# A change to a kernel

A Trainium2 kernel in raw Bass. Each change is traced through the code before it is run; then its result is given, and at the end why.

## The inputs

From the reference program:

~~~python
D_MODEL = 1024
BATCH = 1
SEQ = 256
DEPTH = 2
DEC_BATCH = 1
DEC_SEQ = 1024
PAST_LEN = 256
GRID_W = 64
N_HEADS = 8
QK_NOPE = 64
QK_ROPE = 32
QK_DIM = QK_NOPE + QK_ROPE
V_HEAD = 64
Q_LORA = 384
KV_LORA = 256
CONV_CH = 512
CONV_K = 3
FNET_GROUPS = 4
N_EXPERTS = 16
EXPERT_FF = 512
CAPACITY_FACTOR = 2
ROPE_THETA = 10000.0
EPS = 1e-6
Q_BLOCK = 128
IN0_COLS = Q_LORA + KV_LORA + QK_ROPE + 3 * CONV_CH
MIX0_OUT = N_HEADS * V_HEAD + CONV_CH
kernel_name = 'hybrid_mla_shortconv_fnet_ec_diffusion_step'
_drawn_inputs = setup_inputs
def setup_inputs(seed: int = 0) -> dict:
    key = jax.random.key(seed)
    ks = iter(jax.random.split(key, 40))
    f32 = jnp.float32
    def nrm(shape, scale):
        return jax.random.normal(next(ks), shape, f32) * scale
    def gain(n):
        return 1.0 + 0.05 * jax.random.normal(next(ks), (n,), f32)
    inp = {}
    inp['x_prompt'] = nrm((BATCH, SEQ, D_MODEL), 1.0)
    inp['x_sample'] = nrm((DEC_BATCH, DEC_SEQ, D_MODEL), 1.0)
    inp['c'] = nrm((DEC_BATCH, D_MODEL), 1.0)
    inp['cache_c_kv_l0'] = nrm((DEC_BATCH, PAST_LEN, KV_LORA), 1.0)
    inp['cache_k_rope_l0'] = nrm((DEC_BATCH, PAST_LEN, QK_ROPE), 1.0)
    inp['c_ctx'] = nrm((D_MODEL,), 1.0)
    inp['norm1_l0'] = gain(D_MODEL)
    inp['norm2_l0'] = gain(D_MODEL)
    inp['w_mod_l0'] = nrm((D_MODEL, 6 * D_MODEL), D_MODEL ** -0.5)
    inp['b_mod_l0'] = nrm((6 * D_MODEL,), 0.02)
    inp['w_in_l0'] = nrm((D_MODEL, IN0_COLS), D_MODEL ** -0.5)
    inp['q_a_norm_l0'] = gain(Q_LORA)
    inp['w_q_up_l0'] = nrm((Q_LORA, N_HEADS * QK_DIM), Q_LORA ** -0.5)
    inp['q_norm_l0'] = gain(QK_DIM)
    inp['kv_a_norm_l0'] = gain(KV_LORA)
    inp['w_kv_up_l0'] = nrm((KV_LORA, N_HEADS * (QK_NOPE + V_HEAD)), KV_LORA ** -0.5)
    inp['k_norm_l0'] = gain(QK_DIM)
    inp['conv_w_l0'] = nrm((CONV_K, CONV_CH), CONV_K ** -0.5)
    inp['w_o_l0'] = nrm((MIX0_OUT, D_MODEL), MIX0_OUT ** -0.5)
    inp['w_router_l0'] = nrm((D_MODEL, N_EXPERTS), D_MODEL ** -0.5)
    inp['w_gate_l0'] = nrm((N_EXPERTS, D_MODEL, EXPERT_FF), D_MODEL ** -0.5)
    inp['w_up_l0'] = nrm((N_EXPERTS, D_MODEL, EXPERT_FF), D_MODEL ** -0.5)
    inp['w_down_l0'] = nrm((N_EXPERTS, EXPERT_FF, D_MODEL), EXPERT_FF ** -0.5)
    inp['norm1_l1'] = gain(D_MODEL)
    inp['norm2_l1'] = gain(D_MODEL)
    inp['w_mod_l1'] = nrm((D_MODEL, 6 * D_MODEL), D_MODEL ** -0.5)
    inp['b_mod_l1'] = nrm((6 * D_MODEL,), 0.02)
    inp['w_f_l1'] = nrm((D_MODEL, D_MODEL), D_MODEL ** -0.5)
    inp['w_router_l1'] = nrm((D_MODEL, N_EXPERTS), D_MODEL ** -0.5)
    inp['w_gate_l1'] = nrm((N_EXPERTS, D_MODEL, EXPERT_FF), D_MODEL ** -0.5)
    inp['w_up_l1'] = nrm((N_EXPERTS, D_MODEL, EXPERT_FF), D_MODEL ** -0.5)
    inp['w_down_l1'] = nrm((N_EXPERTS, EXPERT_FF, D_MODEL), EXPERT_FF ** -0.5)
    return inp
def setup_inputs(seed=0):
    import zlib
    import numpy as np
    out = dict(_drawn_inputs(seed))
    spreads = {}
    factors = {'cache_c_kv_l0': 3.856,
     'cache_k_rope_l0': 6.15,
     'q_a_norm_l0': 5.23,
     'q_norm_l0': 8.0,
     'k_norm_l0': 7.612,
     'b_mod_l1': 2.693,
     'norm1_l1': 2.677,
     'norm2_l1': 3.282}
    for name, (base, spread) in spreads.items():
        noise = np.random.default_rng([zlib.crc32(name.encode()), seed]).standard_normal(out[name].shape)
        drawn = base * np.exp(spread * noise) if base else spread * noise
        out[name] = __import__('jax').numpy.asarray(drawn.astype(out[name].dtype))
    for name, factor in factors.items():
        out[name] = (out[name] * factor).astype(out[name].dtype)
    return out
~~~

## The kernel

This version passes the check below. Parts that the changes do not touch are left out, as marked.

~~~python
from contextlib import ExitStack, contextmanager
import numpy as np
import concourse.bass as bass
from concourse import mybir
F32 = mybir.dt.float32
F32R = mybir.dt.float32r
U32 = mybir.dt.uint32
ALU = mybir.AluOpType
ACT = mybir.ActivationFunctionType
AX = mybir.AxisListType
P = 128
D = 1024
KD = D // P
# ... lines 14 to 16 left out
PT, ST, CT = SEQ // P, DEC // P, PAST // P
KEYT = NT + CT
HEADS, NOPE, ROPE, VH = 8, 64, 32, 64
QK = NOPE + ROPE
# ... lines 21 to 27 left out
CAP_S, CAP_P = 2 * DEC // NE, 2 * SEQ // NE
SLOTS = CAP_S + CAP_P
GROUPS = 4
GW = D // GROUPS
HG = GW // 2
# ... lines 33 to 37 left out
class Chain:
    def __init__(self, eng, sem):
        self.eng, self.sem, self.base, self.n = eng, sem, 0, 0
    def add(self, instruction):
        instruction.then_inc(self.sem, 1)
        self.n += 1
    def settle(self):
        self.eng.wait_ge(self.sem, self.base + self.n)
    def link(self, instruction):
        self.add(instruction)
        self.settle()
    @contextmanager
    def over(self, count, per):
        start = self.base + self.n
        with self.eng.Fori(0, count) as i:
            self.base, self.n = start + i * per, 0
            yield i
            assert self.n == per, f"{self.n} links in the loop, {per} said"
        self.base, self.n = start + count * per, 0
# ... lines 57 to 64 left out
def wait(eng, sem, value):
    if not isinstance(value, int) or value > 0:
        eng.wait_ge(sem, value)
def turns(eng, count, body, ch=None, per=0):
# ... lines 69 to 72 left out
class Stage:
# ... lines 74 to 82 left out
    def sb(self, name, shape, dt=F32):
        return self.stack.enter_context(self.nc.sbuf_tensor(f"{self.name}_{name}", shape, dt))
    def ps(self, name, banks=1):
        return self.stack.enter_context(self.nc.psum_tensor(f"{self.name}_{name}", [P, banks * BANK], F32))
    def sem(self, name):
        self.own.append(self.nc.alloc_semaphore(f"{self.name}_{name}"))
        return self.own[-1]
    def sems(self, name, n):
        return [self.sem(f"{name}{k}") for k in range(n)]
def four_banks(ps):
    return [ps[:, b * BANK:(b + 1) * BANK] for b in range(4)]
class Modulation:
    CH, NA, Q = 512, 2, 4
    def __init__(self, s, t, per, layer, first, end, banks, room=None):
        self.NB = len(room) if room else end - first
        self.t, self.per, self.layer, self.first, self.end = t, per, layer, first, end
# ... lines 99 to 106 left out
        self.tp, self.acc, self.total = banks[0], banks[1:1 + self.NA], banks[1 + self.NA]
        self.rows_in, self.w_in = s.sem("rows_in"), s.sems("w_mod_in", self.NB)
        self.turned, self.zeroed, self.gains_kept, self.silu_done = s.sem("turned"), s.sem("zeroed"), s.sem("gains_kept"), s.sem("silu_done")
        self.summed, self.moved, self.added, self.fetched = s.sems("summed", self.NB), s.sem("moved"), s.sem("added"), s.sem("fetched")
        self.biased, self.columns, self.rows_out = s.sem("biased"), s.sem("columns"), s.sem("rows_out")
# ... lines 112 to 135 left out
    def tensor_start(self, pe):
        tp, rows = self.tp, self.rows
# ... lines 138 to 254 left out
def projections(nc, t, per, w_in, w_lat_in, w_conv_in):
    TP = 4
    HALF = NT // 2 - 1
    with Stage(nc, "proj") as s:
# ... lines 259 to 285 left out
        tp = [s.ps(f"tp{b}") for b in range(2)]
# ... lines 287 to 291 left out
        x_in, rope_in = s.sems("x_in", 2), s.sem("rope_in")
        ms_ready, x_ready, h_ready = s.sem("ms_ready"), s.sem("x_ready"), s.sem("h_ready")
        tp_full, tp_free = s.sems("tp_full", 2), s.sems("tp_free", 2)
# ... lines 295 to 306 left out
        def tiles(eng, body, ch=None, per_turn=0):
# ... lines 308 to 325 left out
        with nc.Block() as block:
# ... lines 327 to 470 left out
            def _(act):
# ... lines 472 to 482 left out
                def keys_values(n, lp_use, rope_cols):
# ... lines 484 to 488 left out
                    act.activation(v_out[:].rearrange("p (h c) -> p h c", h=HEADS), kv[:, :, NOPE:NOPE + VH], ACT.Copy).then_inc(kv_kept, 1)
# ... lines 490 to 493 left out
                def root(n, sums, src, ready):
                    act.wait_ge(sums, n + 1)
                    act.activation(src[:, 1, :], src[:, 0, :], ACT.Sqrt, bias=eps[:], scale=1.0 / QK).then_inc(ready, 1)
                def queries_kept(n, use):
                    wait(act, q_stored, 16 * n)
                    for b in range(2):
                        act.wait_ge(tp_full[b], use + 1)
                        act.activation(q_out[:, b * BANK:(b + 1) * BANK], tp[b][0:QK, :], ACT.Copy).then_inc(tp_free[b], 1)
                def tile(n, i, u, more):
# ... lines 503 to 508 left out
                    act.activation(lrstd[:, 0:1], lms[:, 0:1], ACT.Sqrt, bias=eps[:], scale=1.0 / QL).then_inc(lms_ready, 1)
                    act.activation(lrstd[:, 1:2], lms[:, 1:2], ACT.Sqrt, bias=eps[:], scale=1.0 / KVL).then_inc(lms_ready, 1)
# ... lines 511 to 514 left out
                    act.activation(u_sb[:], cv[0][:], ACT.Copy).then_inc(u_kept, 1)
# ... lines 516 to 522 left out
                    act.activation(gate_b[:, :, bass.ts(n, P)], cv[0][:].rearrange("p (j c) -> p j c", j=CJ), ACT.Copy).then_inc(b_kept, 1)
# ... lines 524 to 534 left out
            def _(dve):
                ch = Chain(dve, v_chain)
                def normalise_x(n, u):
                    dve.wait_ge(ms_ready, n + 1)
                    ch.link(dve.reciprocal(rstd[:], rstd[:]))
                    dve.tensor_scalar(xh[:], x_t[u][:], rstd[:], None, ALU.mult).then_inc(x_ready, 1)
                def normalise_heads(src, dst, ms_, ready_in, n, gain, freed, ready):
                    dve.wait_ge(ready_in, n + 1)
                    ch.link(dve.reciprocal(ms_[:, 1, :], ms_[:, 1, :]))
                    first = dve.tensor_tensor(dst[:], src, ms_[:, 1, :].unsqueeze(2).broadcast_to([P, HEADS, QK]), ALU.mult)
                    if freed is None:
                        ch.link(first)
                    else:
                        first.then_inc(freed, 1)
# ... lines 549 to 557 left out
                    dve.tensor_tensor(pair[:, :, :, 0], turn[:, 0, :, :], turn[:, 1, :, :], ALU.subtract).then_inc(ready, 1)
                    dve.tensor_tensor(pair[:, :, :, 1], turn[:, 2, :, :], turn[:, 3, :, :], ALU.add).then_inc(ready, 1)
                def sums(sq, ready_in, n, out, ready):
                    dve.wait_ge(ready_in, n + 1)
                    dve.tensor_reduce(out[:, 0, :], sq[:], AX.X, ALU.add).then_inc(ready, 1)
                def modulate(n, i, u):
                    for b in range(2):
                        dve.wait_ge(tp_full[b], x_use(n) + 1)
                        cols = slice(4 * b, 4 * b + 4)
                        dve.tensor_tensor(h_t[u][:, cols, :], tp[b][:].rearrange("p (k c) -> p k c", k=4),
                                          per.scale1[:, i, cols].unsqueeze(2).broadcast_to([P, 4, P]), ALU.mult).then_inc(tp_free[b], 1)
                        dve.wait_ge(tp_free[b], x_use(n) + 1)
                        dve.tensor_tensor(h_t[u][:, cols, :], h_t[u][:, cols, :],
                                          per.shift1[:, i, cols].unsqueeze(2).broadcast_to([P, 4, P]), ALU.add).then_inc(h_ready, 1)
                def keys_kept(n, use):
                    wait(dve, k_stored, 16 * n)
                    for b in range(2):
                        dve.wait_ge(tp_full[b], use + 1)
                        dve.tensor_copy(k_out[:, b * BANK:(b + 1) * BANK], tp[b][0:QK, :]).then_inc(tp_free[b], 1)
                def tile(n, i, u, more):
# ... lines 578 to 580 left out
                    dve.scalar_tensor_tensor(out=lat[u][:, 0:QL], in0=lp[:, 0:QL], scalar=lrstd[:, 0:1], in1=lat_gain[:, 0:QL],
                                             op0=ALU.mult, op1=ALU.mult).then_inc(lat_ready, 1)
                    dve.scalar_tensor_tensor(out=lat[u][:, QL:QL + KVL], in0=lp[:, BANK:BANK + KVL], scalar=lrstd[:, 1:2],
                                             in1=lat_gain[:, QL:QL + KVL], op0=ALU.mult, op1=ALU.mult).then_inc(lat_ready, 1)
# ... lines 585 to 589 left out
                    dve.tensor_tensor(gated[:, :, bass.ts(n, P)], cv[1][:].rearrange("p (j c) -> p j c", j=CJ),
                                      u_sb[:].rearrange("p (j c) -> p j c", j=CJ), ALU.mult).then_inc(c_kept, 1)
# ... lines 592 to 601 left out
                def convolve(j):
# ... lines 603 to 611 left out
                    dve.tensor_tensor(gate_b[:, j, :], gate_b[:, j, :], taps[:], ALU.mult).then_inc(mixed, 1)
# ... lines 613 to 631 left out
def attention(nc, t, per, name, q_first, q_tiles, k_first, nk, rest_of_modulation=False):
    K = nk * P
    SCALE = float(QK) ** -0.5
    PAIRS = q_tiles // 2
    spans = [(lo, min(lo + BANK, K)) for lo in range(0, K, BANK)]
    with Stage(nc, name) as s:
# ... lines 638 to 643 left out
        total, inv = [s.sb(f"total{b}", [P, 1]) for b in range(2)], s.sb("inv", [P, 1])
# ... lines 645 to 647 left out
        keys_in, vals_in, q_in, o_out = s.sem("keys_in"), s.sem("vals_in"), s.sems("q_in", 2), s.sems("o_out", 2)
        s_full, neg_ready, p_ready, p_scaled = s.sem("s_full"), s.sem("neg_ready"), s.sem("p_ready"), s.sem("p_scaled")
        t_full, v_kept, a_kept = s.sem("t_full"), s.sem("v_kept"), s.sem("a_kept")
        o_full, o_kept, chain = s.sem("o_full"), s.sem("o_kept"), s.sem("chain")
        def tiles(eng, body, ch=None, per_turn=0):
# ... lines 653 to 668 left out
        with nc.Block() as block:
# ... lines 670 to 743 left out
            def _(act):
                def exp(n, h):
# ... lines 746 to 748 left out
                    act.activation(pr[b][:], sc[b][:, 0:K], ACT.Exp, bias=neg[b][:], scale=SCALE, accum_out=total[b][:]).then_inc(p_ready, 1)
                def tile(n, i, u, more):
                    for h in range(HEADS):
                        b = h % 2
                        if K > BANK:
                            act.wait_ge(t_full, HEADS * n + h + 1)
                            wait(act, o_full, count(n, h, 1))
                            act.activation(pr_t[b][:, BANK:K], sc[b][:, BANK:K], ACT.Copy).then_inc(a_kept, 1)
# ... lines 757 to 764 left out
                    act.activation(o_sb[u][:], o_ps[u][:], ACT.Copy).then_inc(o_kept, 1)
# ... lines 766 to 776 left out
            def _(dve):
                ch = Chain(dve, chain)
                def maximum(n, h):
# ... lines 780 to 783 left out
                    dve.tensor_scalar(neg[b][:], top[:], -SCALE, None, ALU.mult).then_inc(neg_ready, 1)
                def tile(n, i, u, more):
                    for h in range(HEADS):
# ... lines 787 to 789 left out
                        dve.tensor_scalar(pr[b][:], pr[b][:], inv[:], None, ALU.mult).then_inc(p_scaled, 1)
# ... lines 791 to 796 left out
                        dve.tensor_copy(pr_t[b][:, 0:min(K, BANK)], sc[b][:, 0:min(K, BANK)]).then_inc(v_kept, 1)
# ... lines 798 to 803 left out
def route(nc, t, per, layer, weights):
    first = layer == 0
    with Stage(nc, f"route{layer}") as s:
# ... lines 807 to 811 left out
        xh_t = [s.sb(f"xh_t{u}", [P, KD, P]) for u in range(2)]
        if first:
# ... lines 814 to 816 left out
            w_o, gate = (weights.gate[1], weights.up[1]), weights.down[1][:, 0:2, :]
# ... lines 818 to 820 left out
        ms, rt = [s.sb(f"ms{u}", [P, 1]) for u in range(2)], [s.sb(f"rt{u}", [P, 1]) for u in range(2)]
# ... lines 822 to 829 left out
        tp = [s.ps(f"tp{b}") for b in range(2)]
# ... lines 831 to 835 left out
        w_r_in, w_o_in, gate_in, a_in, x_in = s.sem("w_r_in"), s.sem("w_o_in"), s.sem("gate_in"), s.sems("a_in", 2), s.sems("x_in", 2)
        scaled, bias_full, bias_kept = s.sem("scaled"), s.sem("bias_full"), s.sem("bias_kept")
        full, gated, y_ready, y_out = s.sem("full"), s.sem("gated"), s.sem("y_ready"), s.sems("y_out", 2)
        ms_ready, xh_ready, xh_out = s.sem("ms_ready"), s.sem("xh_ready"), s.sems("xh_out", 2)
        tp_full, v_kept, a_kept = s.sem("tp_full"), s.sem("v_kept"), s.sem("a_kept")
        lg_full, lg_kept, lg_turned, shifted, raised = s.sem("lg_full"), s.sem("lg_kept"), s.sem("lg_turned"), s.sem("shifted"), s.sem("raised")
        logits_kept, aff_ready, wide_full, wide_kept = s.sem("logits_kept"), s.sem("aff_ready"), s.sem("wide_full"), s.sem("wide_kept")
        best_ready, cols_full, a_chain, chain = s.sem("best_ready"), s.sem("cols_full"), s.sem("a_chain"), s.sem("chain")
        def steps(eng, body, ch=None, per_turn=0):
# ... lines 845 to 855 left out
        def exists(n):
            return not isinstance(n, int) or 0 <= n < NT
        with nc.Block() as block:
            @block.sync
            def _(sp):
                sp.dma_start(w_r[:], t[f"w_router_l{layer}"].rearrange("(k p) e -> p k e", p=P)).then_inc(w_r_in, 16)
                if first:
# ... lines 863 to 865 left out
                    for c in range(2):
                        sp.dma_start(gate[:, c, :], t["mod_rows_l0"][c, 2 * D:3 * D].partition_broadcast(P)).then_inc(gate_in, 16)
                else:
                    sp.dma_start(x_all[:, 0:PT, :], t["x1"][0].rearrange("(n p) d -> p n d", p=P)).then_inc(x_in[0], 16)
                    sp.dma_start(x_all[:, PT:NT, :], t["x1"][1].rearrange("(n p) d -> p n d", p=P)).then_inc(x_in[1], 16)
# ... lines 871 to 877 left out
                def tile(n, i, u):
                    if first:
# ... lines 880 to 883 left out
                        sp.dma_start(x_t[u][:], t["x"][bass.ts(n, P), :]).then_inc(x_in[u], 16)
# ... lines 885 to 895 left out
                sp.wait_ge(ms_ready, NT)
# ... lines 897 to 908 left out
            def _(pe):
# ... lines 910 to 919 left out
                def turn(n, u):
                    if exists(n):
                        pe.wait_ge(xh_ready, n + 1)
                        for b, kept in ((0, v_kept), (1, a_kept)):
                            wait(pe, kept, n)
                            for j in range(4):
                                k = 4 * b + j
                                last = pe.transpose(tp[b][:, j * P:(j + 1) * P], xh[u][:, k * P:(k + 1) * P], per.ident[:])
                            last.then_inc(tp_full, 1)
                def router(n, u):
                    if exists(n):
                        pe.wait_ge(v_kept, n + 1)
                        pe.wait_ge(a_kept, n + 1)
                        wait(pe, lg_kept, n)
                        for k in range(KD):
                            last = pe.matmul(lg[0:NE, 0:P], w_rs[:, condition(n), k, :], xh_t[u][:, k, :], start=(k == 0), stop=(k == KD - 1))
                        last.then_inc(lg_full, 1)
# ... lines 937 to 948 left out
                if first:
# ... lines 950 to 968 left out
                for m, src in enumerate((at_f[1], best[1], at_f[0], best[0])):
                    cap = src.shape[1]
                    last = pe.transpose(tp[0][0:cap, m * NE:(m + 1) * NE], src[:], per.ident[0:NE, 0:NE])
                last.then_inc(cols_full, 1)
            @block.scalar
            def _(act):
                ch = Chain(act, a_chain)
                act.wait_ge(chain, 1)
                act.wait_ge(bias_full, 1)
                act.activation(bias[:], lg[0:NE, 0:2], ACT.Copy).then_inc(bias_kept, 1)
                act.wait_ge(bias_kept, 1)
                def turned_kept(n, u):
                    if exists(n):
                        act.wait_ge(tp_full, 2 * n + 2)
                        wait(act, lg_full, n - 1)
                        act.activation(xh_t[u][:, KD // 2:KD, :].rearrange("p k c -> p (k c)"), tp[1][:], ACT.Copy).then_inc(a_kept, 1)
                def logits_out(n):
                    if exists(n):
                        c = condition(n)
# ... lines 988 to 995 stand in the diff
                        elif isinstance(n, int) and n in (0, PT):
                            act.wait_ge(x_in[condition(n)], 16)
# ... lines 998 to 1003 stand in the diff
                act.wait_ge(shifted, 1)
                flat = logits[:].rearrange("p n e -> p (n e)")
                act.activation(flat, flat, ACT.Exp).then_inc(raised, 1)
                if mod:
                    mod.scalar(act)
            @block.vector
            def _(dve):
                ch = Chain(dve, chain)
                ch.link(dve.memset(eps[:], EPS))
                dve.wait_ge(w_r_in, 16)
                for c in range(2):
                    dve.tensor_tensor(w_rs[:, c, :, :], w_r[:], per.scale2[layer][:, c, :].unsqueeze(2).broadcast_to([P, KD, NE]),
                                      ALU.mult).then_inc(scaled, 1)
# ... lines 1017 to 1026 stand in the diff
                            wait(dve, y_out[u], 16 * i)
                            wait(dve, ms_ready, n - 1)
                            dve.tensor_tensor(y_t[u][:], acc[u], gate[:, condition(n), :], ALU.mult).then_inc(gated, 1)
                            dve.wait_ge(gated, n + 1)
                            dve.wait_ge(x_in[u], 16 * (i + 1))
                            dve.tensor_tensor(y_t[u][:], y_t[u][:], x_t[u][:], ALU.add).then_inc(y_ready, 1)
                        dve.wait_ge(ms_ready, n + 1)
                        ch.link(dve.reciprocal(rt[u][:], rt[u][:]))
# ... lines 1035 to 1040 stand in the diff
                dve.tensor_copy(logits[:].rearrange("p n e -> p (n e)"), wide[:, 0:NT * NE]).then_inc(logits_kept, 1)
                dve.wait_ge(logits_kept, 1)
                ch.link(dve.tensor_reduce(top[:], logits[:], AX.X, ALU.max))
                dve.tensor_tensor(logits[:], logits[:], top[:].unsqueeze(2).broadcast_to([P, NT, NE]), ALU.subtract).then_inc(shifted, 1)
                dve.wait_ge(raised, 1)
                ch.link(dve.tensor_reduce(den[:], logits[:], AX.X, ALU.add))
                ch.link(dve.reciprocal(den[:], den[:]))
                dve.tensor_tensor(logits[:], logits[:], den[:].unsqueeze(2).broadcast_to([P, NT, NE]), ALU.mult).then_inc(aff_ready, 1)
# ... lines 1049 to 1055 left out
                for c, lo, hi, cap in ((0, 0, SEQ, CAP_P), (1, SEQ, TOK, CAP_S)):
                    src = aff[:, lo:hi]
                    for r in range(cap // 8):
                        eight = slice(8 * r, 8 * r + 8)
                        ch.link(dve.max(best[c][:, eight], src))
                        ch.add(dve.max_index(at[c][:, eight], best[c][:, eight], src))
                        ch.add(dve.match_replace(left[:, 0:hi - lo], best[c][:, eight], src, -1.0))
                        ch.settle()
                        src = left[:, 0:hi - lo]
                    dve.tensor_copy(at_f[c][:], at[c][:]).then_inc(best_ready, 1)
                dve.wait_ge(cols_full, 1)
                dve.tensor_copy(per.at_s[:], tp[0][:, 0:NE])
                dve.tensor_copy(per.g_s[:], tp[0][:, NE:2 * NE])
                dve.tensor_copy(per.at_p[:], tp[0][0:CAP_P, 2 * NE:3 * NE])
                dve.tensor_copy(per.g_p[:], tp[0][0:CAP_P, 3 * NE:4 * NE])
                if mod:
                    mod.vector(dve)
class Weights:
    def __init__(self, s, t, layer):
        self.gate, self.up = ([s.sb(f"{m}{u}", [P, KD, FF]) for u in range(2)] for m in ("w_gate", "w_up"))
        self.down = [s.sb(f"w_down{u}", [P, KF, D]) for u in range(2)]
        self.gate_up_in, self.down_in = s.sems("gate_up_in", 2), s.sems("down_in", 2)
        self.gate_d, self.up_d = (t[f"{m}_l{layer}"].rearrange("e (k p) f -> p (e k) f", p=P) for m in ("w_gate", "w_up"))
        self.down_d = t[f"w_down_l{layer}"].rearrange("e (k p) d -> p (e k) d", p=P)
    def load_gate_up(self, eng, e, u):
        for w, src in ((self.gate, self.gate_d), (self.up, self.up_d)):
            eng.dma_start(w[u][:], src[:, bass.ts(e, KD), :]).then_inc(self.gate_up_in[u], 16)
    def load_down(self, eng, e, u):
        eng.dma_start(self.down[u][:], self.down_d[:, bass.ts(e, KF), :]).then_inc(self.down_in[u], 16)
    def load(self, eng, e, u):
        self.load_gate_up(eng, e, u)
        self.load_down(eng, e, u)
def experts(nc, t, per, layer, weights):
    groups = [(0, 3), (3, 6), (6, 8)]
    wg, wu, wd, wgu_in, wd_in = weights.gate, weights.up, weights.down, weights.gate_up_in, weights.down_in
    with Stage(nc, f"experts{layer}") as s:
        scale, shift, gate = (s.sb(m, [P, KD, SLOTS]) for m in ("scale", "shift", "gate"))
# ... lines 1093 to 1102 left out
        tp = [s.ps(f"tp{b}") for b in range(2)]
# ... lines 1104 to 1106 left out
        spread, g_ready, x_in = s.sem("spread"), s.sem("g_ready"), s.sems("x_in", 2)
        tp_full, tp_kept, h_ready = s.sem("tp_full"), s.sem("tp_kept"), s.sem("h_ready")
# ... lines 1109 to 1120 left out
        with nc.Block() as block:
# ... lines 1122 to 1131 left out
            def _(pool):
                def fetch(e):
                    if e >= 2:
                        pool.wait_ge(tp_full, 3 * (e - 1))
                    for dst, src, at in ((xs, 1, per.at_s), (xp, 0, per.at_p)):
                        pool.indirect_dma_start(dst[e % 2][:], None, t["xh"][src], bass.IndirectOffsetOnAxis(at[:, e:e + 1], 0)).then_inc(x_in[e % 2], 16)
                def affinities(e):
                    if e >= 2:
                        pool.wait_ge(to_kept, 4 * (e - 1))
                    for dst, src in ((g_s, per.g_s), (g_p, per.g_p)):
                        pool.tensor_copy(dst[e % 2][:], src[:, e:e + 1]).then_inc(g_ready, 1)
                def scatter(e):
# ... lines 1144 to 1146 left out
                    for dst, src, at in ((1, ys, per.at_s), (0, yp, per.at_p)):
                        pool.indirect_dma_start(t["x1"][dst], bass.IndirectOffsetOnAxis(at[:, e:e + 1], 0), src[e % 2][:], None,
                                                compute_op=ALU.add).then_inc(y_out, 16)
# ... lines 1150 to 1160 left out
            def _(pe):
                def turn_in(e, i, u, g):
                    lo, hi = groups[g]
                    if g == 0:
                        pe.wait_ge(x_in[u], 32 * (i + 1))
# ... lines 1166 to 1171 left out
                    last.then_inc(tp_full, 1)
                def up_part(e, i, u, between):
                    pe.wait_ge(wgu_in[u], 32 * (i + 1))
                    pe.wait_ge(h_ready, 3 * e + 3)
# ... lines 1176 to 1218 left out
            def _(act):
# ... lines 1220 to 1223 left out
                def rows_out(e, u, piece):
                    m, half = divmod(piece, 2)
                    rows, dst, g = ((CAP_S, ys, g_s), (CAP_P, yp, g_p))[m]
# ... lines 1227 to 1230 left out
                    act.activation(dst[u][:, half * BANK:(half + 1) * BANK], to[half][0:rows, :], ACT.Copy, scale=g[u][:]).then_inc(to_kept, 1)
# ... lines 1232 to 1242 left out
            def _(dve):
                for dst, src in ((scale, per.scale2[layer]), (shift, per.shift2[layer]), (gate, per.gate2[layer])):
                    for c, lo, hi in ((1, 0, CAP_S), (0, CAP_S, SLOTS)):
                        dve.tensor_copy(dst[:, :, lo:hi], src[:, c, :].unsqueeze(2).broadcast_to([P, KD, hi - lo])).then_inc(spread, 1)
                dve.wait_ge(spread, 6)
                def hidden(e, j):
                    dve.wait_ge(silu_ready, KF * e + j + 1)
                    dve.tensor_tensor(hid[:, j, :], act_sb[j % 2][:], gu[j % 2][:, SLOTS:2 * SLOTS], ALU.mult).then_inc(hid_ready, 1)
                def modulate(e, u, g):
                    lo, hi = groups[g]
                    dve.wait_ge(tp_full, 3 * e + g + 1)
                    dve.tensor_tensor(h_t[u][:, lo:hi, :], turn_bank(u, g)[:, 0:(hi - lo) * SLOTS].rearrange("p (k c) -> p k c", c=SLOTS),
                                      scale[:, lo:hi, :], ALU.mult).then_inc(tp_kept, 1)
                    dve.wait_ge(tp_kept, 3 * e + g + 1)
                    dve.tensor_tensor(h_t[u][:, lo:hi, :], h_t[u][:, lo:hi, :], shift[:, lo:hi, :], ALU.add).then_inc(h_ready, 1)
                def gated(e, u, g):
                    lo, hi = groups[g]
                    dve.wait_ge(dn_full, 3 * e + g + 1)
                    dve.tensor_tensor(y_t[:, lo:hi, :], down_bank(u, g)[:, 0:(hi - lo) * SLOTS].rearrange("p (k c) -> p k c", c=SLOTS),
                                      gate[:, lo:hi, :], ALU.mult).then_inc(dn_kept, 1)
# ... lines 1263 to 1274 left out
def fourier(nc, t, per):
    PAIRS = 1 + ST // 2
    HP, HS = SEQ // 2, DEC // 2
    KP, KS = HP + 1, HS + 1
    CE = GROUPS * HG
    with Stage(nc, "fourier") as s:
        x_a, x_b = s.sb("x_a", [P, PAIRS, D]), s.sb("x_b", [P, PAIRS, D])
# ... lines 1282 to 1286 left out
        q_t = fold[:, GROUPS * D:GROUPS * (D + HP + HS)].rearrange("p (g k) -> p g k", g=GROUPS)
        p_mid = s.sb("p_mid", [GROUPS, KP + KS])
        w_mid = s.sb("w_mid", [GROUPS, D])
        h_even, h_odd = s.sb("h_even", [P, PAIRS, CE + GROUPS]), s.sb("h_odd", [P, PAIRS, CE])
        edge = s.sb("edge", [2, 2, CE + GROUPS])
# ... lines 1292 to 1298 stand in the diff
        cos_c, sin_c = s.sb("cos_c", [P, HG]), s.sb("sin_c", [P, HG])
        alt_c, odd_c = s.sb("alt_c", [P, GROUPS, GROUPS]), s.sb("odd_c", [1, HG])
        edge_n = s.sb("edge_n", [2, KP + KS])
        partner = s.sb("partner", [P, PAIRS], U32)
# ... lines 1303 to 1309 stand in the diff
        first_out, far_out = s.sem("first_out"), s.sem("far_out")
        y_ready, y_out, a_chain, chain = s.sem("y_ready"), s.sem("y_out"), s.sem("a_chain"), s.sem("chain")
        def bank(n):
# ... lines 1313 to 1318 stand in the diff
                for g in range(GROUPS):
                    yield [(w[:, g, 0, e], slice(0, BANK), [(cos_c[:], w_even[:, g, e]), (odd_c[:], w_odd[0:1, g, e])])]
                    yield [(w[:, g, 1, e], slice(0, BANK), [(sin_c[:], w_odd[:, g, e])])]
                yield [(w_mid[:, e], slice(0, BANK), [(alt_c[:, g, :], w_even[:, g, e]) for g in range(GROUPS)])]
            for g in range(GROUPS + 1):
                c = slice(g * HG, (g + 1) * HG if g < GROUPS else CE + GROUPS)
                done = [(p_t[:, g, 0:KP] if g < GROUPS else p_mid[:, 0:KP], slice(0, KP),
                         [(h_even[:, 0, c], cos_p[:]), (edge[:, 0, c], edge_n[:, 0:KP])])]
                if g < GROUPS:
                    done.append((q_t[:, g, 0:HP], slice(256, 256 + HP), [(h_odd[:, 0, c], sin_p[:])]))
                yield done
            for g in range(GROUPS + 1):
                c = slice(g * HG, (g + 1) * HG if g < GROUPS else CE + GROUPS)
                for lo, hi in ((0, KS // 2 + 1), (KS // 2 + 1, KS)):
                    yield [(p_t[:, g, KP + lo:KP + hi] if g < GROUPS else p_mid[:, KP + lo:KP + hi], slice(0, hi - lo),
                            [(h_even[:, 1 + j, c], cos_s[:, j, lo:hi]) for j in range(ST // 2)] + [(edge[:, 1, c], edge_n[:, KP + lo:KP + hi])])]
                if g < GROUPS:
                    yield [(q_t[:, g, HP:HP + HS], slice(0, HS), [(h_odd[:, 1 + j, c], sin_s[:, j, :]) for j in range(ST // 2)])]
        N_W, N_PROMPT = 2 * (2 * GROUPS + 1), GROUPS + 1
        N_PRODUCTS = N_W + N_PROMPT + 3 * GROUPS + 2
        OUT = [(0, slice(0, HP), slice(0, HP)), (1, slice(KP, KP + P), slice(HP, HP + P)), (None, slice(HP, KP + KS, KS), None)]
        OUT += [(1 + j, slice(KP + j * P, KP + (j + 1) * P), slice(HP + j * P, HP + (j + 1) * P)) for j in range(1, ST // 2)]
        with nc.Block() as block:
            @block.sync
            def _(sp):
                for g in range(GROUPS):
                    sp.dma_start(w[:, g, :, :], t["w_f_pairs"][g].rearrange("a p e -> p a e")).then_inc(w_in, 16)
                for dst, name in ((cos_c[:], "chan_cos"), (sin_c[:], "chan_sin"), (odd_c[:], "chan_odd"),
                                  (alt_c[:].rearrange("p g a -> p (g a)"), "chan_alt")):
                    sp.dma_start(dst, t[name]).then_inc(w_in, 16)
                for q in range(PAIRS):
                    sp.dma_start(x_a[:, q, :], near(t["x2"], q)).then_inc(x_in[q], 16)
                for dst, name in ((cos_p[:], "pos_cos_p"), (sin_p[:], "pos_sin_p"), (edge_n[:], "pos_edge")):
# ... lines 1352 to 1357 stand in the diff
                sp.dma_start(x_mid[0:1, :], t["x2"][0][SEQ // 2:SEQ // 2 + 1, :]).then_inc(mid_in, 16)
                sp.dma_start(x_mid[1:2, :], t["x2"][1][DEC // 2:DEC // 2 + 1, :]).then_inc(mid_in, 16)
                for n, (q, _, _) in enumerate(OUT):
                    sp.wait_ge(y_ready, n + 1)
                    if q is None:
                        sp.wait_ge(first_out, 32)
                        for c, mid in ((0, SEQ // 2), (1, DEC // 2)):
                            sp.dma_start(t["y"][c][mid:mid + 1, :], x_mid[c:c + 1, :]).then_inc(y_out, 16)
                    else:
                        sp.dma_start(near(t["y"], q), x_a[:, q, :]).then_inc(y_out, 16)
                sp.wait_ge(y_out, 16 * (PAIRS + 2))
            @block.gpsimd
            def _(pool):
                pool.dma_start(partner[:], t["partner"]).then_inc(partner_in, 16)
                pool.wait_ge(partner_in, 16)
                for q in range(PAIRS):
                    pool.indirect_dma_start(x_b[:, q, :], None, t["x2"][min(q, 1)], bass.IndirectOffsetOnAxis(partner[:, q:q + 1], 0)).then_inc(far_in[q], 16)
                pool.dma_start(norm_g, t["norm1_l1"].partition_broadcast(P)).then_inc(scale_in, 16)
# ... lines 1376 to 1381 stand in the diff
                        pool.indirect_dma_start(t["y"][min(q, 1)], bass.IndirectOffsetOnAxis(partner[:, q:q + 1], 0),
                                                x_b[:, q, :], None).then_inc(first_out if q < 2 else far_out, 16)
                pool.wait_ge(far_out, 16 * (PAIRS - 2))
            @block.tensor
            def _(pe):
                pe.wait_ge(w_folded, 2 * GROUPS)
# ... lines 1388 to 1396 stand in the diff
                        for m, (stationary, moving) in enumerate(terms):
                            last = pe.matmul(bank(n)[0:dst.shape[0], cols], stationary, moving, start=(m == 0), stop=(m == len(terms) - 1))
                    last.then_inc(full, 1)
                pe.wait_ge(kept, N_PRODUCTS)
                for n, (q, ks, qs) in enumerate(OUT):
# ... lines 1402 to 1415 left out
            def _(act):
                ch = Chain(act, a_chain)
                act.wait_ge(chain, 1)
                def move(n, results):
                    act.wait_ge(full, n + 1)
                    for m, (dst, cols, _) in enumerate(results):
                        done = act.activation(dst, bank(n)[0:dst.shape[0], cols], ACT.Copy)
                        if m < len(results) - 1:
# ... lines 1424 to 1437 stand in the diff
                    if q is not None:
                        act.wait_ge(tile_full, n + 1)
                        if n >= 2:
                            act.wait_ge(tile_used, n - 1)
                        act.activation(work[:, 2 + n % 2, :], banks[:, (4 * n % 8 + 2) * BANK:(4 * n % 8 + 4) * BANK], ACT.Copy).then_inc(odd_kept, 1)
# ... lines 1443 to 1489 stand in the diff
                    dve.wait_ge(tile_full, n + 1)
                    if n:
                        dve.wait_ge(y_ready, n)
                    even = banks[:, (4 * n % 8) * BANK:(4 * n % 8 + 2) * BANK]
                    odd = work[:, 2 + n % 2, :]
                    if q is None:
                        dve.tensor_tensor(work[0:2, 0, :], even[0:2, :], gate_mid[:], ALU.mult).then_inc(tile_used, 1)
                        dve.wait_ge(tile_used, n + 1)
                        dve.tensor_tensor(x_mid[:], x_mid[:], work[0:2, 0, :], ALU.add).then_inc(y_ready, 1)
                        continue
                    dve.wait_ge(odd_kept, n + 1 if n < 2 else n)
                    ch.link(dve.tensor_tensor(work[:, 0, :], even, odd, ALU.subtract))
                    dve.tensor_tensor(work[:, 1, :], even, odd, ALU.add).then_inc(tile_used, 1)
                    dve.wait_ge(tile_used, n + 1)
                    for m in range(2):
                        ch.add(dve.tensor_tensor(work[:, m, :], work[:, m, :], gate[:, min(q, 1), :], ALU.mult))
                    ch.settle()
                    ch.link(dve.tensor_tensor(x_a[:, q, :], x_a[:, q, :], work[:, 0, :], ALU.add))
                    dve.tensor_tensor(x_b[:, q, :], x_b[:, q, :], work[:, 1, :], ALU.add).then_inc(y_ready, 1)
def _trunk(nc, t):
    with Stage(nc, "all") as s:
# ... lines 1511 to 1519 left out
        with Stage(nc, "w_in") as w:
            w_in = w.sb("w_in", [P, KD, IN0]), w.sem("w_lat_in"), w.sem("w_conv_in")
            first_modulation(nc, layer_0, per, *w_in)
            projections(nc, layer_0, per, *w_in)
# ... lines 1524 to 1602 left out
~~~

## The check

Each version is built for the chip and then run in the instruction-level simulator with its race detector on. The run must end, and the outputs must be finite and agree with the reference within bounds. A version can fail by a data race, a semaphore race, a deadlock, NaN or inf, wrong values, a read of memory that it has not written, or a refusal by the build. The simulator fills memory that was never written with NaN and refuses most reads of bytes that still belong to an earlier tile.

## Change 1, to the kernel above

~~~diff
--- before.py
+++ after.py
@@ -988,8 +988,6 @@
                         act.wait_ge(lg_full, n + 1)
                         act.activation(lg_t[:, bass.ts(n, P)], lg[0:NE, 0:P], ACT.Identity, bias=bias[:, c:c + 1]).then_inc(lg_kept, 1)
                 def step(n, i, u):
-                    turned_kept(n - 1, 1 - u)
-                    logits_out(n - 2)
                     if exists(n):
                         if first:
                             act.wait_ge(y_ready, n + 1)
@@ -998,6 +996,8 @@
                         wait(act, xh_ready, n - 1)
                         ch.link(act.activation(junk, stream(n, u), ACT.Square, accum_out=ms[u][:]))
                         act.activation(rt[u][:], ms[u][:], ACT.Sqrt, bias=eps[:], scale=1.0 / D).then_inc(ms_ready, 1)
+                    turned_kept(n - 1, 1 - u)
+                    logits_out(n - 2)
                 steps(act, step, ch, 2)
                 step(NT, NT // 2, 0)
                 step(NT + 1, NT // 2, 1)
@@ -1017,10 +1017,6 @@
                 if first:
                     dve.wait_ge(gate_in, 32)
                 def step(n, i, u):
-                    if exists(n - 1):
-                        dve.wait_ge(tp_full, 2 * (n - 1) + 1)
-                        wait(dve, lg_full, n - 2)
-                        dve.tensor_copy(xh_t[1 - u][:, 0:KD // 2, :].rearrange("p k c -> p (k c)"), tp[0][:]).then_inc(v_kept, 1)
                     if exists(n):
                         if first:
                             dve.wait_ge(full, n + 1)
@@ -1035,6 +1031,10 @@
                         wait(dve, xh_out[u], 16 * i)
                         wait(dve, tp_full, 2 * n - 2)
                         dve.tensor_scalar(xh[u][:], stream(n, u), rt[u][:], None, ALU.mult).then_inc(xh_ready, 1)
+                    if exists(n - 1):
+                        dve.wait_ge(tp_full, 2 * (n - 1) + 1)
+                        wait(dve, lg_full, n - 2)
+                        dve.tensor_copy(xh_t[1 - u][:, 0:KD // 2, :].rearrange("p k c -> p (k c)"), tp[0][:]).then_inc(v_kept, 1)
                 steps(dve, step, ch, 2)
                 step(NT, NT // 2, 0)
                 dve.wait_ge(lg_turned, 1)
@@ -1292,7 +1292,8 @@
         scale, gate = s.sb("scale", [P, 2, D]), s.sb("gate", [P, 2, D])
         x_mid, gate_mid = s.sb("x_mid", [2, D]), s.sb("gate_mid", [2, D])
         work = s.sb("work", [P, 4, D])
-        norm_g, shift_rows = work[:, 1, :], work[0:2, 2:4, :]
+        halves = s.sb("halves", [P, 2, D])
+        norm_g, shift_rows = halves[:, 0, :], gate[0:2, :, :]
         ms, rt, eps = s.sb("ms", [P, PAIRS, 2]), s.sb("rt", [P, PAIRS, 2]), s.sb("eps", [P, 1])
         cos_s, sin_s = s.sb("cos_s", [P, ST // 2, KS]), s.sb("sin_s", [P, ST // 2, HS])
         cos_p, sin_p = s.sb("cos_p", [P, KP]), s.sb("sin_p", [P, HP])
@@ -1303,7 +1304,9 @@
         banks = s.ps("banks", 8)
         w_in, tables_in, x_in, scale_in = s.sem("w_in"), s.sem("tables_in"), s.sems("x_in", PAIRS), s.sem("scale_in")
         shift_in, late_in, mid_in = s.sem("shift_in"), s.sem("late_in"), s.sem("mid_in")
-        w_folded, ms_ready, h_ready = s.sem("w_folded"), s.sem("ms_ready"), s.sem("h_ready")
+        w_folded, ms_ready, roots_ready, far_ready = s.sem("w_folded"), s.sem("ms_ready"), s.sem("roots_ready"), s.sem("far_ready")
+        scale_ready, even_ready, odd_ready = s.sem("scale_ready"), s.sem("even_ready"), s.sem("odd_ready")
+        p_chain = s.sem("p_chain")
         full, kept = s.sem("full"), s.sem("kept")
         tile_full, odd_kept, tile_used = s.sem("tile_full"), s.sem("odd_kept"), s.sem("tile_used")
         partner_in, far_in = s.sem("partner_in"), s.sems("far_in", PAIRS)
@@ -1313,6 +1316,15 @@
             return banks[:, (n % 8) * BANK:(n % 8 + 1) * BANK]
         def near(x, q):
             return x[0][0:P, :] if q == 0 else x[1][(q - 1) * P:q * P, :]
+        def columns(x):
+            x = x.rearrange("p (g c) -> p g c", g=GROUPS)
+            return x[:, :, 1:HG], x[:, :, GW - 1:HG:-1], x[:, :, 0:1], x[:, :, HG:HG + 1]
+        def fold_even(eng, ch, dst, src):
+            first, second, zero, mid = columns(src)
+            main = dst[:, 0:CE].rearrange("p (g c) -> p g c", g=GROUPS)
+            ch.add(eng.tensor_tensor(main[:, :, 1:HG], first, second, ALU.add))
+            ch.add(eng.tensor_copy(main[:, :, 0:1], zero))
+            ch.add(eng.tensor_copy(dst[:, CE:CE + GROUPS].unsqueeze(2), mid))
         def products():
             for half in range(2):
                 e = slice(half * BANK, (half + 1) * BANK)
@@ -1352,6 +1364,7 @@
                     sp.dma_start(dst, t[name]).then_inc(tables_in, 16)
                 sp.dma_start(cos_s[:], t["pos_cos_s"].rearrange("(j p) k -> p j k", p=P)).then_inc(tables_in, 16)
                 sp.dma_start(sin_s[:], t["pos_sin_s"].rearrange("(j p) k -> p j k", p=P)).then_inc(tables_in, 16)
+                sp.wait_ge(scale_ready, 2)
                 for c in range(2):
                     sp.dma_start(gate[:, c, :], t["mod_rows"][c, 2 * D:3 * D].partition_broadcast(P)).then_inc(late_in, 16)
                 sp.dma_start(gate_mid[:], t["mod_rows"][:, 2 * D:3 * D]).then_inc(mid_in, 16)
@@ -1376,6 +1389,21 @@
                 for c in range(2):
                     pool.dma_start(scale[:, c, :], t["mod_rows"][c, D:2 * D].partition_broadcast(P)).then_inc(scale_in, 16)
                     pool.dma_start(shift_rows[:, c, :], t["mod_rows"][c, 0:D].partition_broadcast(2)).then_inc(shift_in, 16)
+                ch = Chain(pool, p_chain)
+                diff = halves[:, 1, :]
+                for q in range(PAIRS):
+                    c = min(q, 1)
+                    pool.wait_ge(far_ready, q + 1)
+                    ch.link(pool.scalar_tensor_tensor(out=diff, in0=x_a[:, q, :], scalar=rt[:, q, 0:1], in1=work[:, 2 + q % 2, :],
+                                                      op0=ALU.mult, op1=ALU.subtract))
+                    pool.wait_ge(scale_ready, 2)
+                    ch.link(pool.tensor_tensor(diff, diff, scale[:, c, :], ALU.mult))
+                    if q < 2:
+                        fold_even(pool, ch, edge[0:1, c, :], diff[0:1, :])
+                        ch.settle()
+                    first, second, _, _ = columns(diff)
+                    pool.tensor_tensor(h_odd[:, q, :].rearrange("p (g c) -> p g c", g=GROUPS)[:, :, 1:HG], first, second, ALU.subtract).then_inc(odd_ready, 1)
+                    pool.wait_ge(odd_ready, q + 1)
                 for n, (q, _, _) in enumerate(OUT):
                     if q is not None:
                         pool.wait_ge(y_ready, n + 1)
@@ -1388,9 +1416,11 @@
                 for n, results in enumerate(products()):
                     if n == N_W:
                         pe.wait_ge(tables_in, 80)
-                        pe.wait_ge(h_ready, 1)
+                        pe.wait_ge(even_ready, 1)
+                        pe.wait_ge(odd_ready, 1)
                     if n == N_W + N_PROMPT:
-                        pe.wait_ge(h_ready, PAIRS)
+                        pe.wait_ge(even_ready, PAIRS)
+                        pe.wait_ge(odd_ready, PAIRS)
                     if n >= 8:
                         pe.wait_ge(kept, n - 7)
                     for dst, cols, terms in results:
@@ -1424,14 +1454,24 @@
                             ch.link(done)
                     done.then_inc(kept, 1)
                 results = enumerate(products())
-                for q in range(PAIRS):
+                def squares(q):
                     act.wait_ge(x_in[q], 16)
                     act.wait_ge(far_in[q], 16)
                     for side, x in enumerate((x_a, x_b)):
                         ch.link(act.activation(work[:, 0, :], x[:, q, :], ACT.Square, accum_out=ms[:, q, side:side + 1]))
                     act.activation(rt[:, q, :], ms[:, q, :], ACT.Sqrt, bias=eps[:], scale=1.0 / D).then_inc(ms_ready, 1)
-                    for _ in range(3):
-                        move(*next(results))
+                squares(0)
+                for q in range(PAIRS):
+                    if q + 1 < PAIRS:
+                        squares(q + 1)
+                    act.wait_ge(roots_ready, q + 1)
+                    if q >= 2:
+                        act.wait_ge(even_ready, q - 1)
+                        act.wait_ge(odd_ready, q - 1)
+                    act.activation(work[:, 2 + q % 2, :], x_b[:, q, :], ACT.Copy, scale=rt[:, q, 1:2]).then_inc(far_ready, 1)
+                    if q:
+                        for _ in range(3):
+                            move(*next(results))
                 for n, result in results:
                     move(n, result)
                 for n, (q, _, _) in enumerate(OUT):
@@ -1443,47 +1483,42 @@
             @block.vector
             def _(dve):
                 ch = Chain(dve, chain)
-                def columns(x):
-                    x = x.rearrange("p (g c) -> p g c", g=GROUPS)
-                    return x[:, :, 1:HG], x[:, :, GW - 1:HG:-1], x[:, :, 0:1], x[:, :, HG:HG + 1]
-                def fold_even(dst, src):
-                    near, far, zero, mid = columns(src)
-                    main = dst[:, 0:CE].rearrange("p (g c) -> p g c", g=GROUPS)
-                    ch.add(dve.tensor_tensor(main[:, :, 1:HG], near, far, ALU.add))
-                    ch.add(dve.tensor_copy(main[:, :, 0:1], zero))
-                    ch.add(dve.tensor_copy(dst[:, CE:CE + GROUPS].unsqueeze(2), mid))
+                def invert(q):
+                    dve.wait_ge(ms_ready, q + 1)
+                    dve.reciprocal(rt[:, q, :], rt[:, q, :]).then_inc(roots_ready, 1)
+                    dve.wait_ge(roots_ready, q + 1)
                 ch.link(dve.memset(eps[:], EPS))
                 ch.add(dve.memset(h_odd[:].rearrange("p q (g c) -> p q g c", g=GROUPS)[:, :, :, 0:1], 0.0))
                 dve.wait_ge(w_in, 16 * (GROUPS + 4))
                 for g in range(GROUPS):
                     dve.tensor_tensor(w_even[:, g, :], w[:, g, 0, :], w[:, g, 1, :], ALU.add).then_inc(w_folded, 1)
                     dve.tensor_tensor(w_odd[:, g, :], w[:, g, 0, :], w[:, g, 1, :], ALU.subtract).then_inc(w_folded, 1)
+                dve.wait_ge(shift_in, 32)
+                for c in range(2):
+                    fold_even(dve, ch, edge[:, c, :], shift_rows[:, c, :])
+                ch.settle()
                 dve.wait_ge(scale_in, 48)
                 for c in range(2):
-                    ch.add(dve.scalar_tensor_tensor(out=scale[:, c, :], in0=scale[:, c, :], scalar=1.0, in1=norm_g, op0=ALU.add, op1=ALU.mult))
-                dve.wait_ge(shift_in, 32)
-                for c in range(2):
-                    fold_even(edge[:, c, :], shift_rows[:, c, :])
-                ch.settle()
+                    dve.scalar_tensor_tensor(out=scale[:, c, :], in0=scale[:, c, :], scalar=1.0, in1=norm_g,
+                                             op0=ALU.add, op1=ALU.mult).then_inc(scale_ready, 1)
+                dve.wait_ge(scale_ready, 2)
+                total = halves[:, 0, :]
                 for q in range(PAIRS):
-                    c = min(q, 1)
-                    total, diff, far = work[:, 1, :], work[:, 2, :], work[:, 3, :]
-                    dve.wait_ge(ms_ready, q + 1)
-                    ch.link(dve.reciprocal(rt[:, q, :], rt[:, q, :]))
-                    ch.link(dve.tensor_scalar(far, x_b[:, q, :], rt[:, q, 1:2], None, ALU.mult))
-                    for dst, op in ((total, ALU.add), (diff, ALU.subtract)):
-                        ch.add(dve.scalar_tensor_tensor(out=dst, in0=x_a[:, q, :], scalar=rt[:, q, 0:1], in1=far, op0=ALU.mult, op1=op))
+                    if q == 0:
+                        invert(0)
+                    dve.wait_ge(far_ready, q + 1)
+                    if q + 1 < PAIRS:
+                        invert(q + 1)
+                    ch.link(dve.scalar_tensor_tensor(out=total, in0=x_a[:, q, :], scalar=rt[:, q, 0:1], in1=work[:, 2 + q % 2, :],
+                                                     op0=ALU.mult, op1=ALU.add))
+                    ch.link(dve.tensor_tensor(total, total, scale[:, min(q, 1), :], ALU.mult))
+                    first, second, zero, mid = columns(total)
+                    main = h_even[:, q, 0:CE].rearrange("p (g c) -> p g c", g=GROUPS)
+                    ch.add(dve.tensor_copy(main[:, :, 0:1], zero))
+                    ch.add(dve.tensor_copy(h_even[:, q, CE:CE + GROUPS].unsqueeze(2), mid))
                     ch.settle()
-                    for dst in (total, diff):
-                        ch.add(dve.tensor_tensor(dst, dst, scale[:, c, :], ALU.mult))
-                    ch.settle()
-                    fold_even(h_even[:, q, :], total)
-                    if q < 2:
-                        fold_even(edge[0:1, c, :], diff[0:1, :])
-                    ch.settle()
-                    near, back, _, _ = columns(diff)
-                    dve.tensor_tensor(h_odd[:, q, :].rearrange("p (g c) -> p g c", g=GROUPS)[:, :, 1:HG], near, back, ALU.subtract).then_inc(h_ready, 1)
-                    dve.wait_ge(h_ready, q + 1)
+                    dve.tensor_tensor(main[:, :, 1:HG], first, second, ALU.add).then_inc(even_ready, 1)
+                    dve.wait_ge(even_ready, q + 1)
                 dve.wait_ge(late_in, 32)
                 dve.wait_ge(mid_in, 48)
                 for n, (q, _, _) in enumerate(OUT):
~~~

### Trace

1. The hunks.
- Route, scalar engine: `turned_kept(n - 1, 1 - u)` and `logits_out(n - 2)` move behind the square and root of tile n. They touch tp[1], xh_t, lg, lg_t, a_kept and lg_kept.
- Route, vector engine: the tp[0] copy with v_kept moves behind the tile-n block.
- Fourier buffers: `halves` [P,2,D] is new. norm_g becomes halves[:,0,:] and shift_rows becomes gate[0:2].
- Fourier semaphores: h_ready goes. roots_ready, far_ready, scale_ready, even_ready, odd_ready and p_chain come.
- columns and fold_even become shared helpers.
- Sync waits scale_ready 2 before loading gate.
- GpSimd computes diff, the edge rows and h_odd.
- TensorE waits on even_ready and odd_ready.
- ScalarE runs squares one tile ahead and writes far into work[:,2+q%2].
- VectorE inverts, folds shifts first, then computes total and h_even.

2. Route, scalar order. Can squares(n) wait on something the moved calls supply? It waits for `y_ready, n + 1` in the first layer and `xh_ready, n - 1`. At n=0 the second is skipped. At n=2 it asks xh_ready 1, which VectorE gives in step 0. ms_ready 3 follows, then turned_kept(1) waits tp_full 4. Turn 1 needs xh_ready 2, v_kept 1 and a_kept 1. a_kept 1 comes from scalar step 1, v_kept 1 from vector step 1. Nothing points forward.

3. Route, vector order. At n=2: `full` 3, ms_ready 3, reciprocal, `tp_full, 2 * n - 2` = 2 (turn 0), xh_ready 3, then tp_full 3 and v_kept 2. Turn 0 needs only xh_ready 1. At the tail, step(NT) does only the copy of tile NT-1, with tp_full 2·NT-1. The new risk is a TensorE that holds back `full` n+1 until v_kept n. The TensorE loop body is left out. The printed router waits are v_kept n+1, a_kept n+1 and lg_kept n, and logits_out lags two tiles, which fits a router two behind; the sequence itself is unseen.

4. Route, reuse. xh[u] is rewritten at tile n after tp_full 2n-2, which counts both halves of turn n-2. rt[u] is rewritten by ScalarE after xh_ready n-1, so the tile n-2 reader has finished. y_t[u] is rewritten after ms_ready n-1 for ScalarE's read. VectorE's own read of tile n-2 is covered because step n-1 ended on tp_full 2n-3, the first half of turn n-2, which waited xh_ready n-1. xh_t[1-u] still waits lg_full n-2 on both engines. The links per pair of steps remain two.

5. Space. halves adds 8192 bytes. In bytes: x_a and x_b 40960; w and fold appear to be 32768 each, though their lines are left out; h_even 10320, h_odd 10240, p_mid 2568, w_mid 4096, edge 4128, scale and gate 16384, x_mid and gate_mid 8192, work 16384, halves 8192, sample tables 16400, small tables about 5300. That is near 208700 of the about 208 KiB the Trainium skill's SBUF page leaves usable. `per` adds an identity of 512 bytes and small tables, apparently 1 to 2 KiB. It seems to fit with 2 to 3 KiB over, but the left-out allocations prevent certainty.

6. gate doubling as shift rows. GpSimd loads shift_rows with shift_in. VectorE waits `shift_in, 32`, folds both rows into edge, then `ch.settle()`. Only afterwards come the two scale_ready increments, and sync waits `scale_ready, 2` before its gate DMAs. The DMA therefore cannot overtake the reads. Sync has issued every table load by then, so VectorE's w_in wait is not behind it.

7. norm_g and total share halves[:,0,:]. `scale_in, 48` covers norm_g and two scales. The two scalar_tensor_tensor instructions read norm_g, and `dve.wait_ge(scale_ready, 2)` precedes the first write to total.

8. First trips in fourier. ScalarE: squares(0) gives ms_ready 1, squares(1) gives 2, then waits roots_ready 1. VectorE: invert(0) waits ms_ready 1, gives roots_ready 1, then waits far_ready 1. ScalarE writes work[:,2] and gives far_ready 1. VectorE invert(1) waits ms_ready 2, already given. ScalarE at q=1 does squares(2), roots_ready 2, far into work[:,3], then three moves. Products 0 to 2 need only w_folded 8, incremented before VectorE reached invert(0).

9. Middle and last. At q=2 ScalarE waits even_ready 1 and odd_ready 1 before reusing work[:,2]. Each is incremented by the last instruction of tile 0 on its engine, after the reads of far are linked. VectorE tile 0 needs far_ready 1 and ms_ready 2, and GpSimd tile 0 needs far_ready 1 and scale_ready 2. At q=4 there is no squares(5), roots_ready 5 comes from invert(4) inside VectorE's q=3, whose far_ready 4 and ms_ready 5 precede, and the waits are 3 and 3. Twelve moves take products 0 to 11, below N_W=18, so none of them is behind TensorE's even_ready wait. No cycle.

10. GpSimd operands. All lie in SBUF; the engine is barred from PSUM only. rt[:,q,0:1] is [P,1] and inverted: ScalarE waited roots_ready q+1 before far_ready q+1. The slice 255..129 step -1 has 127 elements, matching 1..127. The skill's GPSIMD page warns that consecutive Pool instructions are no barrier between cores; here each dependent pair is separated by `ch.link`, and the edge fold stays on partition 0. The Trainium skill does not say whether scalar_tensor_tensor is offered on GpSimd; that remains a build risk.

11. Values. diff = x_a·rt − far, scaled, then first minus second: the removed formula. edge partition 0 is written by VectorE's shift fold and then overwritten by GpSimd for q<2. GpSimd waited `scale_ready, 2`, which follows the settle, so diff lands last and partition 1 keeps the shift. h_odd column 0 comes from the memset, covered by the same settle, thus before even_ready.

12. diff reuse. odd_ready is waited at q+1 before the next diff write, and the edge fold is settled before it. TensorE at N_W waits odd_ready 1, covering edge[:,0]; at N_W+5 it waits 5, covering edge[:,1]. h_even's zero and mid copies settle before the counted add.

13. Output phase. ScalarE writes work[:,2+n%2] after tile_full n+1, and TensorE had waited even_ready 5 and odd_ready 5, so far's readers are finished. VectorE's writes to work[:,0], x_a and x_b follow tile_full likewise; squares' junk writes precede ms_ready 5. GpSimd reaches its stores after tile 4, and y_ready does not depend on them.

14. Weighing. No ordering fault appears in the printed lines. The riskiest new access is edge partition 0, written by two engines, closed by `pool.wait_ge(scale_ready, 2)`. The remaining doubts are space, GpSimd's instruction and the unseen TensorE loop in route. The forecast is a pass.

Verdict before the run: it passes the check (chance of passing: 77 in 100).

### Result

The version was refused by the build.

~~~text
ValueError: I-8782: Engine Pool is invalid for TensorScalarPtr instruction. Must be DVE. A scalar_tensor_tensor runs only on the Vector engine (DVE), and the compiler refuses the program. Use nc.vector.scalar_tensor_tensor
  line 1635, in kernel: _trunk(nc, t)
  line 1562, in _trunk: fourier(nc, layer_1, per)
  line 1382, in fourier: @block.gpsimd
  line 1397, in _: ch.link(pool.scalar_tensor_tensor(out=diff, in0=x_a[:, q, :], scalar=rt[:, q, 0:1], in1=work[:, 2 + q % 2, :],
~~~

## Trying a fix

Step 10 left this open as a build risk: line 1397 issues `scalar_tensor_tensor` as `pool.`, and the message for I-8782 allows a `scalar_tensor_tensor` only on DVE. The repair can keep `diff` on GpSimd with another instruction; `tensor_tensor` with a broadcast `rt` avoids any pointer scalar. No other printed `pool.` line repeats it.

~~~diff
--- before.py
+++ after.py
@@ -1395,6 +1395,6 @@
                     c = min(q, 1)
                     pool.wait_ge(far_ready, q + 1)
-                    ch.link(pool.scalar_tensor_tensor(out=diff, in0=x_a[:, q, :], scalar=rt[:, q, 0:1], in1=work[:, 2 + q % 2, :],
-                                                      op0=ALU.mult, op1=ALU.subtract))
+                    ch.link(pool.tensor_tensor(diff, x_a[:, q, :], rt[:, q, 0:1].broadcast_to([P, D]), ALU.mult))
+                    ch.link(pool.tensor_tensor(diff, diff, work[:, 2 + q % 2, :], ALU.subtract))
                     pool.wait_ge(scale_ready, 2)
                     ch.link(pool.tensor_tensor(diff, diff, scale[:, c, :], ALU.mult))
~~~

Two linked `tensor_tensor` instructions compute x_a·rt and then subtract the far half, so `diff` has its former value and GpSimd keeps the work. `p_chain` gains one link per tile, counted by `Chain`; no buffer is added, and the build had already passed fourier's allocations. Both reads stay behind `far_ready` and ahead of `odd_ready`. The remaining risks are the broadcast operand on GpSimd and an ordering fault that the refusal hid; both look small. Chance of passing: 86 in 100.

The patched version passed the check.

The patched version passed, so `tensor_tensor` with the broadcast `rt` builds on GpSimd, and in this run the values and order hold; it was not run on a chip. The patch cures the fault for the check. `diff` stays on GpSimd, at the price of one more linked instruction per tile and the fused form. The run does not prove the route reordering by itself. The printed code shows no other place to mend.

## Why change 1 failed

The rule comes from the message: a `scalar_tensor_tensor` runs only on the Vector engine, whatever memory its operands lie in. Before the change this subtraction was a `dve.scalar_tensor_tensor`, issued in the loop over `((total, ALU.add), (diff, ALU.subtract))`, so it stood on an engine that has the instruction. The build stops at the moved call, before any semaphore or value is tested.

On a chip. The build refuses this version, so no program exists and nothing reaches a chip.

The trace in hindsight. Step 10 found the deciding doubt but did not settle it. "All lie in SBUF; the engine is barred from PSUM only" answers a question about memory. Operands that GpSimd can reach do not make the instruction exist on that engine. Step 14 called the `edge` ordering the riskiest new access, although that ordering was closed, and left this doubt among the remaining ones with a pass as the forecast.

The printed code gave the moved call no support. In the first kernel every printed `scalar_tensor_tensor` is a `dve` call, and the only printed Pool compute instruction is `pool.tensor_copy`. The change therefore introduced a pair of instruction and engine with no printed precedent. The Trainium skill's GPSIMD page names `tensor_copy` and a `tensor_tensor` add among that engine's operations, and `tensor_tensor`, as a multiply with a broadcast operand and then a subtract, was enough for the patched version.

The semaphore counts of steps 8, 9 and 12 recount correctly. Step 5's sum also recounts to 208,700 bytes, on its stated guesses, and the patched version, which adds no buffer, passed.

To carry over. When a change moves arithmetic from VectorE to GpSimd, check each instruction kind against the engine as well as each operand against the memory. A `scalar_tensor_tensor` must stay on VectorE; to keep the work on GpSimd, write it as instructions which that engine has.
